# A change to a kernel

A Trainium2 kernel in Tile. Each change is traced through the code before it is run; then its result is given, and at the end why.

## The inputs

From the reference program:

~~~python
D_MODEL = 1024
BATCH = 1
SEQ = 256
DEPTH = 2
CTX_LEN = 256
GRID_W = 64
N_HEADS = 16
HEAD_DIM = D_MODEL // N_HEADS
D_FF = 2816
N_MIXERS = 2
NA_KH_MAX = 8
NA_KW = 16
NA_QC = 16
NA_KBW = 2 * NA_KW
CONV_W = 3
ROPE_BASE = 10000.0
N_MOD = 9
N_NA_LAYERS = (DEPTH + N_MIXERS - 1) // N_MIXERS
N_CONV_LAYERS = DEPTH // N_MIXERS
DN_ALPHA = (2.0 * DEPTH) ** 0.25
DN_BETA = (8.0 * DEPTH) ** -0.25
LN_EPS = 1e-6
kernel_name = "hybrid_natten_shortconv_deepnorm_dit"
_drawn_inputs = setup_inputs
def setup_inputs(seed: int = 0) -> dict:
    key = jax.random.key(seed)
    ks = jax.random.split(key, 16)
    D, F = D_MODEL, D_FF
    def nrm(k, shape, s):
        return jax.random.normal(k, shape, jnp.float32) * s
    return {
        "x": nrm(ks[0], (BATCH, SEQ, D), 1.0),
        "c": nrm(ks[1], (BATCH, D), 1.0),
        "ctx": nrm(ks[2], (BATCH, CTX_LEN, D), 1.0),
        "c_ctx": nrm(ks[3], (D,), 1.0),
        "ada_w": nrm(ks[4], (DEPTH, D, N_MOD * D), 0.5 * D ** -0.5),
        "ada_b": nrm(ks[5], (DEPTH, N_MOD * D), 0.02),
        "ln_g": 1.0 + nrm(ks[6], (DEPTH, 3, D), 0.02),
        "ln_b": nrm(ks[7], (DEPTH, 3, D), 0.02),
        "ffn_w_in": nrm(ks[8], (DEPTH, 2, D, 2 * F), D ** -0.5),
        "ffn_w_out": nrm(ks[9], (DEPTH, 2, F, D), DN_BETA * F ** -0.5),
        "na_w_qkv": nrm(ks[10], (N_NA_LAYERS, D, 3 * D), D ** -0.5),
        "na_w_out": nrm(ks[11], (N_NA_LAYERS, D, D), DN_BETA * D ** -0.5),
        "na_rpb": nrm(ks[12], (N_NA_LAYERS, N_HEADS, 2 * NA_KH_MAX - 1, 2 * NA_KW - 1), 0.1),
        "sc_w_in": nrm(ks[13], (N_CONV_LAYERS, D, 3 * D), D ** -0.5),
        "sc_conv": nrm(ks[14], (N_CONV_LAYERS, CONV_W, D), CONV_W ** -0.5),
        "sc_w_out": nrm(ks[15], (N_CONV_LAYERS, D, D), DN_BETA * D ** -0.5),
    }
def setup_inputs(seed=0):
    import zlib
    import numpy as np
    out = dict(_drawn_inputs(seed))
    spreads = {}
    factors = {'ctx': 200.0, 'ada_b': 4.438, 'na_rpb': 64.0, 'c_ctx': 8.0}
    for name, (base, spread) in spreads.items():
        noise = np.random.default_rng([zlib.crc32(name.encode()), seed]).standard_normal(out[name].shape)
        drawn = base * np.exp(spread * noise) if base else spread * noise
        out[name] = jnp.asarray(drawn.astype(out[name].dtype))
    for name, factor in factors.items():
        out[name] = (out[name] * factor).astype(out[name].dtype)
    return out
~~~

## The kernel

This version passes the check below.

~~~python
from contextlib import ExitStack
from itertools import islice
import concourse.bass as bass
import concourse.tile as tile
from concourse import mybir
from concourse.masks import make_identity
from concourse._compat import with_exitstack
F32 = mybir.dt.float32
F32R = mybir.dt.float32r
AF = mybir.ActivationFunctionType
ALU = mybir.AluOpType
AX = mybir.AxisListType
PSUM = bass.MemoryType.PSUM
P = 128
D = 1024
FF = 2816
KC = D // P
NH = 16
HD = 64
ALPHA = float((2.0 * 2) ** 0.25)
EPS = 1e-6
NP = FF // 256
UK = 2
KU = KC // UK
UN = UK * 512
NACT = 38
S2 = 7
WB = (4, 6, 6)
PB = {"mm": 3, "at": 3, "tp": 2}
W_EARLY = 60
ADA_LATE = 100
LN_EARLY = 60
LEAD = 6
XAT = 1
LN_LAG = 5
G_LAG = 3
@with_exitstack
def backbone_kernel(
    ctx: ExitStack,
    tc: tile.TileContext,
    x, c, ctxt, c_ctx, ada_w, ada_b, ln_g, ln_b,
    ffn_w_in, ffn_w_out, na_w_qkv, na_w_out, na_rpb_rev,
    sc_w_in, sc_conv, sc_w_out, rope_tab, win_mask, out,
):
    nc = tc.nc
    sync = nc.sync
    cp = ctx.enter_context(tc.tile_pool(name="cp", bufs=1))
    wp = ctx.enter_context(tc.tile_pool(name="wp", bufs=3))
    ap = ctx.enter_context(tc.tile_pool(name="ap", bufs=NACT))
    sp = ctx.enter_context(tc.tile_pool(name="sp", bufs=2))
    pp = ctx.enter_context(tc.tile_pool(name="pp", bufs=4, space=PSUM))
    ctx.enter_context(tc.manual_schedule(engines={mybir.EngineType.PE}))
    phase = tc.tile_pool(name="ph0", bufs=1)
    hp = phase.__enter__()
    uid = [0]
    w_early = [0]
    ext = [0, 0]
    ada_late = [0]
    def nm(s):
        uid[0] += 1
        return f"{s}_{uid[0]}"
    def act(dt=F32, s="a"):
        return ap.tile([P, 512], dt, tag="act", name=nm(s))
    def bank(tag, s):
        return pp.tile([P, 512], F32, tag=tag, bufs=PB[tag], name=nm(s))
    def mmb(s="mm", t=0):
        return bank("at" if t % 2 else "mm", s)
    def tpb(s="tp"):
        return bank("tp", s)
    def split(src, hi, lo):
        nc.scalar.activation(hi, src, AF.Copy)
        nc.vector.tensor_tensor(out=lo, in0=src, in1=hi.bitcast(F32), op=ALU.subtract)
    clock = [0]
    waiting = []
    background = [None, 0.0, 0.0]
    class Late:
        def __init__(self, n, fn):
            self.due, self.fn, self.val, self.done = clock[0] + n, fn, None, False
            waiting.append(self)
        def get(self):
            if not self.done:
                self.done = True
                waiting.remove(self)
                self.val = self.fn()
            return self.val
    def settle():
        while waiting:
            waiting[0].get()
    def bg_step():
        with tc.high_priority(offset=-ada_late[0]):
            if next(background[0], 0) == 0:
                background[0] = None
    def tick(n=1):
        clock[0] += n
        for w in [w for w in waiting if w.due <= clock[0]]:
            w.get()
        background[2] += background[1] * n
        while background[0] is not None and background[2] >= 1:
            background[2] -= 1
            bg_step()
    def set_background(gen, rate):
        background[:] = [gen, rate, 0.0]
    def drain():
        while background[0] is not None:
            bg_step()
    def mmu(ps, ops, first, last):
        n = len(ops)
        for i, (lh, ll, rh, rl) in enumerate(ops):
            nc.tensor.matmul(ps, lh, rh, start=first and i == 0, stop=False)
            nc.tensor.matmul(ps, lh, rl, start=False, stop=False)
        for i, (lh, ll, rh, rl) in enumerate(ops):
            nc.tensor.matmul(ps, ll, rh, start=False, stop=last and i == n - 1)
    def wunit(srcs, kn, s):
        raw = wp.tile([P, UN], F32, tag="wr", bufs=WB[0], name=nm(s + "r"))
        ext[1] += 1
        if ext[0] and ext[1] % 4 == 0:
            hi = hp.tile([P, UN], F32R, tag="whx", bufs=2, name=nm(s + "h"))
            lo = hp.tile([P, UN], F32R, tag="wlx", bufs=2, name=nm(s + "l"))
        else:
            hi = wp.tile([P, UN], F32R, tag="wh", bufs=WB[1], name=nm(s + "h"))
            lo = wp.tile([P, UN], F32R, tag="wl", bufs=WB[2], name=nm(s + "l"))
        rv, hv, lv = (t[:, :kn * 512].rearrange("p (a b) -> p a b", a=kn) for t in (raw, hi, lo))
        with tc.high_priority(offset=w_early[0]):
            for src, c in srcs:
                sync.dma_start(rv[:, :, c:c + src.shape[2]], src)
            split(raw[:, :kn * 512], hi[:, :kn * 512], lo[:, :kn * 512])
        return hv, lv
    def wrows(w, r0, n, c0, s):
        src = w[r0:r0 + n * P, c0:c0 + 512].rearrange("(k p) n -> p k n", p=P)
        return wunit([(src, 0)], n, s)
    def wpair(w, u, c0, c1, s):
        if c1 == c0 + 256:
            return wrows(w, u * UK * P, UK, c0, s)
        src = w[u * UK * P:(u + 1) * UK * P, :].rearrange("(k p) n -> p k n", p=P)
        return wunit([(src[:, :, c0:c0 + 256], 0), (src[:, :, c1:c1 + 256], 256)], UK, s)
    ident = cp.tile([P, P], F32, tag="ident", name="ident")
    make_identity(nc, ident)
    lnc = cp.tile([P, 2], F32, tag="lnc", name="lnc")
    nc.gpsimd.memset(lnc[:, 0:1], EPS)
    nc.gpsimd.memset(lnc[:, 1:2], -0.5)
    cst = cp.tile([P, KC, 32], F32, tag="cst", name="cst")
    nc.vector.memset(cst, 0.0)
    warm = cp.tile([1, 1], F32, tag="warm", name="warm")
    nc.gpsimd.memset(warm, 0.0)
    nc.scalar.activation(warm, warm, AF.Silu)
    crow = cp.tile([16, P], F32, tag="crow", name="crow")
    sync.dma_start(crow[0:8], c[0].rearrange("(a b) -> a b", b=P))
    sync.dma_start(crow[8:16], c_ctx.rearrange("(a b) -> a b", b=P))
    pt = tpb("ctp")
    nc.tensor.transpose(pt[:, 0:16], crow, ident[0:16, 0:16])
    nc.scalar.activation(cst[:, :, 0:2], pt[:, 0:16].rearrange("p (v k) -> p k v", v=2), AF.Silu)
    ones = cp.tile([P, 32], F32, tag="ones", name="ones")
    nc.vector.memset(ones, 1.0)
    sel = cp.tile([P, 4], F32, tag="sel", name="sel")
    idv = ident.rearrange("p (o m e) -> p o m e", o=2, m=2)
    nc.vector.tensor_tensor(out=sel.rearrange("p (m v) -> p m v", m=2), in0=idv[:, 0, :, 0:2],
                            in1=idv[:, 1, :, 0:2], op=ALU.add)
    win_sb = cp.tile([P, 64], F32, tag="wmask", name="wmask")
    rope = cp.tile([P, 2, 4, HD], F32, tag="rope", name="rope")
    scr = [tc.dram_tile([2, 9 * D], F32, name=f"scr{i}") for i in range(2)]
    bscr = tc.dram_tile([NH, 64, 7, 64], F32, name="bscr")
    def ada(vecs):
        acc = {}
        for l, m in dict.fromkeys((l, m) for l, m, _ in vecs):
            for k in range(KC):
                w = hp.tile([P, D], F32, tag="ar", bufs=3, name=nm("ar"))
                sync.dma_start(w, ada_w[l, k * P:(k + 1) * P, m * D:(m + 1) * D])
                for i, vec in enumerate(vecs):
                    if vec[:2] != (l, m):
                        continue
                    if k == 0:
                        acc[i] = [hp.tile([P, 512], F32, tag="acc", bufs=4, name=nm("acc")) for _ in range(2)]
                    sc = cst[:, k, vec[2]:vec[2] + 1]
                    for h in range(2):
                        src, a = w[:, h * 512:(h + 1) * 512], acc[i][h]
                        if k == 0:
                            nc.vector.tensor_scalar(a, src, sc, None, op0=ALU.mult)
                        else:
                            nc.vector.scalar_tensor_tensor(out=a, in0=src, scalar=sc, in1=a,
                                                           op0=ALU.mult, op1=ALU.add)
                yield 1
        n = 2 * len(vecs)
        bt = hp.tile([P, 512], F32, tag="adab", name=nm("adab"))
        for i, (l, m, v) in enumerate(vecs):
            sync.dma_start(bt[64 * i:64 * i + 64],
                           bass.AP(ada_b.tensor, ada_b.offset + (l * 9 + m) * D, [[512, 2], [0, 32], [1, 512]]))
        yield 1
        yield 1
        yield 1
        rows = hp.tile([P, 512], F32, tag="adar", name=nm("adar"))
        ps = tpb("ada")
        for i in range(len(vecs)):
            for h in range(2):
                j = 2 * i + h
                nc.tensor.matmul(ps[32 * j:32 * j + 32, :], ones, acc[i][h], start=True, stop=True)
        nc.vector.tensor_tensor(out=rows[:32 * n], in0=ps[:32 * n], in1=bt[:32 * n], op=ALU.add)
        for i, (l, m, v) in enumerate(vecs):
            sync.dma_start(scr[l][v, m * D:(m + 1) * D].rearrange("(a b) -> a b", b=512),
                           rows[64 * i:64 * i + 64:32, :])
        yield 1
    def stream(*groups):
        for g in groups:
            yield from ada(g)
    def row_bc(src, half, s):
        t = act(F32, s)
        sync.dma_start(t, bass.AP(src.tensor, src.offset + half * 512, [[0, P], [1, 512]]))
        return t
    def mod_rows(l, m, s):
        return [row_bc(scr[l][0, m * D:(m + 1) * D], h, s) for h in range(2)]
    def ln_rows(l, i):
        return ([row_bc(ln_g[l, i], h, "lng") for h in range(2)],
                [row_bc(ln_b[l, i], h, "lnb") for h in range(2)])
    def fold_cols(l, v, m, ln):
        r = sp.tile([32, P], F32, tag="mrow", bufs=2, name=nm("mrow"))
        for i, src in enumerate((scr[l][v, (m + 1) * D:(m + 2) * D], scr[l][v, m * D:(m + 1) * D],
                                 ln_g[ln[0], ln[1]], ln_b[ln[0], ln[1]])):
            sync.dma_start(r[8 * i:8 * i + 8], src.rearrange("(a b) -> a b", b=P))
        def rest():
            ps = tpb("mcT")
            nc.tensor.transpose(ps[:, 0:32], r, ident[0:32, 0:32])
            c = sp.tile([P, 6, KC], F32, tag="gcol", bufs=2, name=nm("gcol"))
            nc.vector.tensor_copy(c[:, 0:4].rearrange("p a b -> p (a b)"), ps[:, 0:32])
            nc.vector.scalar_tensor_tensor(out=c[:, 4], in0=c[:, 0], scalar=1.0, in1=c[:, 2], op0=ALU.add, op1=ALU.mult)
            nc.vector.scalar_tensor_tensor(out=c[:, 5], in0=c[:, 0], scalar=1.0, in1=c[:, 3], op0=ALU.add, op1=ALU.mult)
            nc.vector.tensor_tensor(out=c[:, 5], in0=c[:, 5], in1=c[:, 1], op=ALU.add)
            return c[:, 4], c[:, 5]
        return Late(6, rest)
    def residual(ps, xt, gate, wgt, alpha, stats=None):
        t = sp.tile([P, 512], F32, tag="tmp", bufs=3, name=nm("res"))
        nc.vector.scalar_tensor_tensor(out=t, in0=ps, scalar=wgt, in1=gate, op0=ALU.mult, op1=ALU.mult)
        if alpha is None:
            nc.vector.tensor_tensor(out=xt, in0=xt, in1=t, op=ALU.add)
        else:
            nc.vector.scalar_tensor_tensor(out=xt, in0=xt, scalar=alpha, in1=t, op0=ALU.mult, op1=ALU.add)
        if stats is not None:
            nc.vector.bn_stats(stats, xt)
    def stat_tile():
        return sp.tile([P, 2, 6], F32, tag="stats", bufs=6, name=nm("st"))
    def finish_stats(st):
        mv = sp.tile([P, 2], F32, tag="mv", bufs=6, name=nm("mv"))
        nc.vector.bn_aggr(mv, st)
        rs = sp.tile([P, 1], F32, tag="rs", bufs=6, name=nm("rs"))
        nc.gpsimd.tensor_tensor(out=rs, in0=mv[:, 1:2], in1=lnc[:, 0:1], op=ALU.add)
        nc.gpsimd.tensor_tensor(out=rs, in0=rs, in1=lnc[:, 1:2], op=ALU.pow)
        return mv, rs
    def modulated(z, mv, rs, GB, lag):
        for h in range(2):
            nc.vector.tensor_scalar(z[h], z[h], mv[:, 0:1], rs, op0=ALU.subtract, op1=ALU.mult)
        def rest():
            G, B = GB.get()
            res = []
            for h in range(2):
                ps = tpb("hT")
                for k in range(4):
                    nc.tensor.transpose(ps[:, k * P:(k + 1) * P], z[h][:, k * P:(k + 1) * P], ident)
                t = sp.tile([P, 512], F32, tag="s2", bufs=S2, name=nm("h"))
                with tc.high_priority(offset=LN_EARLY):
                    for k in range(4):
                        nc.scalar.activation(t[:, k * P:(k + 1) * P], ps[:, k * P:(k + 1) * P], AF.Identity,
                                             bias=B[:, 4 * h + k:4 * h + k + 1], scale=G[:, 4 * h + k:4 * h + k + 1])
                    hi, lo = act(F32R, "hTh"), act(F32R, "hTl")
                    split(t, hi, lo)
                res.append((hi, lo))
            return res
        return Late(lag, rest)
    def hsl(hT, k):
        hi, lo = hT.get()[k // 4]
        s = (k % 4) * P
        return hi[:, s:s + P], lo[:, s:s + P]
    def lead_in(np):
        r = range(KU)
        o = [(0, 0, u) for u in r] + [(0, 1, u) for u in r[:2]] + [(1, 0, u) for u in r] + [(1, 1, u) for u in r[:2]]
        o += [(t, 1, u) for u in r[2:] for t in range(2)]
        return o + [(t, p, u) for p in range(2, np) for u in r for t in range(2)]
    def panels(cols, w, hTs, order, done, s):
        units, banks = {}, {}
        for t, p, u in order:
            if (p, u) not in units:
                units[p, u] = wpair(w, u, *cols[p], s)
            if (t, p) not in banks:
                banks[t, p] = mmb(s, t)
            hi, lo = units[p, u]
            ops = [(*hsl(hTs[t], UK * u + i), hi[:, i], lo[:, i]) for i in range(UK)]
            mmu(banks[t, p], ops, u == 0, u == KU - 1)
            if u == KU - 1:
                done(p, t, banks.pop((t, p)))
            yield
            tick()
    def run(gen):
        for _ in gen:
            pass
    def gated(func, finish, s):
        part, res = {}, []
        def done(p, t, bk):
            g = sp.tile([P, 256], F32, tag="s2", bufs=S2, name=nm("sil"))
            nc.scalar.activation(g, bk[:, 0:256], func)
            nc.vector.tensor_tensor(out=g, in0=g, in1=bk[:, 256:512], op=ALU.mult)
            part[p, t] = g
            if t == 1:
                def rest():
                    ps = tpb(s)
                    for i in range(2):
                        g = part.pop((p, i))
                        for j in range(2):
                            nc.tensor.transpose(ps[:, j * 256 + i * P:j * 256 + (i + 1) * P], g[:, j * P:(j + 1) * P], ident)
                    return finish(p, ps)
                res.append(Late(G_LAG, rest))
        return done, res
    def order_skew(nu):
        u = [(n, i) for n in range(2) for i in range(nu)]
        o = []
        for i in range(len(u) + LEAD):
            if i < len(u):
                o.append((0, *u[i]))
            if i >= LEAD:
                o.append((1, *u[i - LEAD]))
        return o
    def order_late(nu):
        e = nu - 1
        banks = ((0, 0), (0, 1), (1, 0))
        o = [(t, n, u) for t, n in banks for u in range(e - 1)]
        o += [(t, n, u) for u in (e - 1, e) for t, n in banks]
        return o + [(1, 1, u) for u in range(nu)]
    def out_gemm(w, lhs, nk, order, evac, s, wrow0=0):
        nu = -(-nk // UK)
        units, banks = {}, {}
        for t, n, u in order:
            k0, kn = u * UK, min(UK, nk - u * UK)
            if (n, u) not in units:
                units[n, u] = wrows(w, wrow0 + k0 * P, kn, n * 512, s)
            if (t, n) not in banks:
                banks[t, n] = mmb(s, t)
            hi, lo = units[n, u]
            mmu(banks[t, n], [(*lhs(k0 + i, t), hi[:, i], lo[:, i]) for i in range(kn)], u == 0, u == nu - 1)
            if u == nu - 1:
                with tc.high_priority(offset=LN_EARLY):
                    evac(t, n, banks[t, n])
            yield
            tick()
    w_in, w_out = ffn_w_in[0, 0], ffn_w_out[0, 0]
    ab0 = [hp.tile([P, 512], F32, tag="acc", bufs=4, name=nm("ab0")) for _ in range(2)]
    for h in range(2):
        nc.vector.memset(ab0[h], 0.0)
        sync.dma_start(ab0[h][0:64], bass.AP(ada_b.tensor, ada_b.offset + h * 512, [[D, 2], [0, 32], [1, 512]]))
    xt = []
    for t in range(4):
        if t < 2:
            xt.append([act(F32, "x") for _ in range(2)])
        else:
            big = hp.tile([P, 2, 512], F32, tag="pt", bufs=4, name=nm("xc"))
            xt.append([big[:, 0], big[:, 1]])
    mcol = cp.tile([P, KC, 2, 2], F32, tag="mcol", name="mcol")
    hT0 = []
    def start_quarter(q):
        ps = tpb("ada")
        for k2 in range(KC // 2):
            w = hp.tile([P, D], F32, tag="ar", bufs=3, name=nm("ar")).rearrange("p (k m c) -> p k m c", k=2, m=2)
            for i in range(2):
                k = 2 * k2 + i
                sync.dma_start(w[:, i], bass.AP(ada_w.tensor, ada_w.offset + k * P * 9 * D + q * 256,
                                                [[9 * D, P], [D, 2], [1, 256]]))
            for j in range(4):
                i, m = j // 2, j % 2
                nc.tensor.matmul(ps[32 * j:32 * j + 32, 0:256], cst[:, 2 * k2 + i, :], w[:, i, m, :],
                                 start=(k2 == 0), stop=(k2 == KC // 2 - 1))
            if k2 % 2:
                yield
            if k2 == XAT:
                for t in range(4):
                    src = x[0] if t < 2 else ctxt[0]
                    sync.dma_start(xt[t][q // 2][:, (q % 2) * 256:(q % 2 + 1) * 256],
                                   src[(t % 2) * P:(t % 2 + 1) * P, q * 256:(q + 1) * 256])
        rows = sp.tile([P, 256], F32, tag="s2", bufs=S2, name=nm("rows"))
        nc.vector.tensor_tensor(out=rows, in0=ps[:, 0:256], in1=ab0[q // 2][:, (q % 2) * 256:(q % 2 + 1) * 256], op=ALU.add)
        def xT(k):
            px = tpb("xT")
            for t in range(4):
                nc.tensor.transpose(px[:, t * P:(t + 1) * P], xt[t][k // 4][:, (k % 4) * P:(k % 4 + 1) * P], ident)
            return px
        def mod(k, px):
            t = sp.tile([P, 512], F32, tag="s2", bufs=S2, name=nm("h"))
            for v in range(2):
                nc.vector.tensor_scalar(t[:, v * 256:(v + 1) * 256], px[:, v * 256:(v + 1) * 256],
                                        mcol[:, k, 1, v:v + 1], mcol[:, k, 0, v:v + 1], op0=ALU.mult, op1=ALU.add)
            hi, lo = act(F32R, "h0h"), act(F32R, "h0l")
            split(t, hi, lo)
            hT0.append((hi, lo))
        px = xT(2 * q)
        yield
        pc = tpb("mc")
        for i in range(2):
            nc.tensor.matmul(pc[:, 4 * i:4 * i + 4], rows[:, i * P:(i + 1) * P], sel, start=True, stop=True)
        pv = pc[:, 0:8].rearrange("p (k m v) -> p k m v", k=2, m=2)
        nc.vector.tensor_copy(mcol[:, 2 * q:2 * q + 2, 0, :], pv[:, :, 0, :])
        nc.vector.tensor_scalar(mcol[:, 2 * q:2 * q + 2, 1, :], pv[:, :, 1, :], 1.0, None, op0=ALU.add)
        mod(2 * q, px)
        yield
        mod(2 * q + 1, xT(2 * q + 1))
        yield
    def f0_mm(ps, units, j, z, ks):
        s = slice(z * 256 + j * P, z * 256 + (j + 1) * P)
        for k in ks:
            hi, lo = units[k // UK]
            lh, ll = hi[:, k % UK, s], lo[:, k % UK, s]
            nc.tensor.matmul(ps, lh, hT0[k][0], start=(k == 0), stop=False)
            nc.tensor.matmul(ps, lh, hT0[k][1], start=False, stop=False)
            nc.tensor.matmul(ps, ll, hT0[k][0], start=False, stop=(k == KC - 1))
    def f0_gate(bk):
        t = sp.tile([P, 512], F32, tag="s2", bufs=S2, name=nm("sil0"))
        nc.scalar.activation(t, bk[0], AF.Silu)
        nc.vector.tensor_tensor(out=t, in0=t, in1=bk[1], op=ALU.mult)
        hi, lo = act(F32R, "gh"), act(F32R, "gl")
        split(t, hi, lo)
        return hi, lo
    def w1(p, us=range(KU)):
        return [wpair(w_in, u, p * 256, FF + p * 256, "w1") for u in us]
    def bias_scratch():
        wm = win_sb.unsqueeze(1).to_broadcast([P, 7, 64])
        for h2 in range(NH // 2):
            raw = sp.tile([P, 7, 64], F32, tag="s2", bufs=S2, name=nm("braw"))
            for i in range(2):
                sync.dma_start(raw[64 * i:64 * i + 64],
                               bass.AP(na_rpb_rev.tensor, na_rpb_rev.offset + (2 * h2 + i) * 465 + 4 * 31 - 48,
                                       [[1, 64], [31, 7], [1, 64]]))
            bt = sp.tile([P, 7, 64], F32, tag="s2", bufs=S2, name=nm("bprep"))
            nc.vector.tensor_tensor(out=bt, in0=raw[:, :, ::-1], in1=wm, op=ALU.add)
            sync.dma_start(bscr[2 * h2:2 * h2 + 2].rearrange("h c a b -> (h c) a b"), bt)
    u0, u1 = [], []
    b0 = [[mmb("f0", z) for z in range(2)] for _ in range(2)]
    b1 = [mmb("f0", z) for z in range(2)]
    run(start_quarter(0))
    for q in range(4):
        nxt = start_quarter(q + 1) if q < 3 else iter(())
        u0 += w1(0, [q])
        u1 += w1(1, [q])
        ks = (2 * q, 2 * q + 1)
        for bk, un, j, z in [(b0[j][z], u0, j, z) for j in range(2) for z in range(2)] + [(b1[z], u1, 0, z) for z in range(2)]:
            f0_mm(bk, un, j, z, ks)
            next(nxt, 0)
        run(nxt)
    sync.dma_start(win_sb, win_mask)
    sync.dma_start(rope, rope_tab.rearrange("(t p) a b -> p t a b", p=P))
    w_early[0] = W_EARLY
    set_background(stream([(0, 2, 0), (0, 2, 1)], [(0, 3, 0), (0, 3, 1)], [(0, 4, 0), (0, 4, 1)],
                          [(0, 5, 0), (0, 6, 0)], [(0, 7, 0), (0, 8, 0)], [(1, 0, 0)]), 0.45)
    ada_late[0] = 0
    stats, gates, hTs = {}, [], {}
    GB = None
    parts = ((0, 4), (4, 8), (8, NP))
    for fh, (p0, p1) in enumerate(parts):
        gT = []
        for p in range(p0, p1):
            units = u0 if p == 0 else u1 if p == 1 else w1(p)
            for j in range(2):
                if p == 0:
                    bk = b0[j]
                elif p == 1 and j == 0:
                    bk = b1
                else:
                    bk = []
                    for z in range(2):
                        bk.append(mmb("f0", z))
                        for k in range(0, KC, 2):
                            f0_mm(bk[z], units, j, z, (k, k + 1))
                            tick()
                gT.append(f0_gate(bk))
        if fh == 0:
            bias_scratch()
            for v in range(2):
                big = hp.tile([P, 2, 512], F32, tag="pt", bufs=4, name=nm("gate"))
                sync.dma_start(big.rearrange("p a b -> p (a b)"),
                               bass.AP(scr[0].tensor, scr[0][v, 2 * D:3 * D].offset, [[0, P], [1, D]]))
                gates.append([big[:, 0], big[:, 1]])
            background[1] = 0.4
            ada_late[0] = ADA_LATE
        def evac(t, n, bank, fh=fh):
            if fh < 2:
                residual(bank, xt[t][n], gates[t // 2][n], 0.5, None if fh else ALPHA)
                return
            if n == 0:
                stats[t] = stat_tile()
            residual(bank, xt[t][n], gates[t // 2][n], 0.5, None, stats[t][:, n])
            if n == 1:
                mv, rs = finish_stats(stats[t])
                hTs[t] = modulated(xt[t], mv, rs, GB[t // 2], LN_LAG + (1 if t else 0))
        if fh == 2:
            drain()
            GB = [fold_cols(0, v, 3, (0, 0)) for v in range(2)]
        nk = 2 * (p1 - p0)
        order = [(t, n, u) for n in range(2) for t in range(4) for u in range(nk // UK)]
        run(out_gemm(w_out, lambda k, t: (gT[k][0][:, t * P:(t + 1) * P], gT[k][1][:, t * P:(t + 1) * P]),
                     nk, order, evac, "w2", wrow0=p0 * 256))
    def new_x(l, i):
        lnr = ln_rows(l, i)
        for t in range(2):
            for h in range(2):
                nc.vector.tensor_tensor(out=xt[t][h], in0=xt[t][h], in1=lnr[0][h], op=ALU.mult)
                nc.vector.tensor_tensor(out=xt[t][h], in0=xt[t][h], in1=lnr[1][h], op=ALU.add)
    def sub_end(w, lhs, nk, l, i, gm, wgt, nxt, s, order):
        gate = mod_rows(l, gm, "gate")
        lnr = None if nxt else ln_rows(l, i)
        GB = fold_cols(nxt[0], 0, nxt[1], (l, i)) if nxt else None
        st, hTs = {}, [None, None]
        def evac(t, n, bank):
            if n == 0:
                st[t] = stat_tile()
            residual(bank, xt[t][n], gate[n], wgt, ALPHA, st[t][:, n])
            if n == 1:
                mv, rs = finish_stats(st[t])
                if nxt:
                    hTs[t] = modulated(xt[t], mv, rs, GB, LN_LAG + t)
                else:
                    for h in range(2):
                        nc.vector.scalar_tensor_tensor(out=xt[t][h], in0=xt[t][h], scalar=mv[:, 0:1], in1=lnr[0][h],
                                                       op0=ALU.subtract, op1=ALU.mult)
                    for h in range(2):
                        nc.vector.scalar_tensor_tensor(out=xt[t][h], in0=xt[t][h], scalar=rs, in1=lnr[1][h],
                                                       op0=ALU.mult, op1=ALU.add)
                        sync.dma_start(out[0, t * P:(t + 1) * P, h * 512:(h + 1) * 512], xt[t][h])
        return out_gemm(w, lhs, nk, order, evac, s), hTs, (lambda: new_x(l, i))
    def lhs_T(tl):
        def f(k, t):
            s = (k % 2) * 256 + t * P
            g = tl[k // 2]
            hi, lo = g.get() if isinstance(g, Late) else g
            return hi[:, s:s + P], lo[:, s:s + P]
        return f
    def ffn(hTs, later, l, j, i, gm, nxt):
        def finish(p, ps):
            hi, lo = act(F32R, "gh"), act(F32R, "gl")
            split(ps, hi, lo)
            return hi, lo
        done, gT = gated(AF.Silu, finish, "gT")
        def done2(p, t, bk):
            done(p, t, bk)
            if p == 1 and t == 1:
                later()
        run(panels([(p * 256, FF + p * 256) for p in range(NP)], ffn_w_in[l, j], hTs, lead_in(NP), done2, "w1"))
        drain()
        g, hTs, later = sub_end(ffn_w_out[l, j], lhs_T(gT), 2 * NP, l, i, gm, 0.5, nxt, "w2", order_skew(NP))
        run(g)
        return hTs, later
    def roped(src, t, which, nh):
        n = nh * HD
        C = rope[:, t, 2 * which, :]
        S = rope[:, t, 2 * which + 1, :].rearrange("p (a b e) -> p a b e", a=2, b=2)
        r1 = sp.tile([P, n], F32, tag="s2", bufs=S2, name=nm("r1"))
        r2 = sp.tile([P, n], F32, tag="tmp", bufs=3, name=nm("r2"))
        nc.vector.tensor_tensor(out=r1.rearrange("p (h d) -> p h d", h=nh), in0=src.rearrange("p (h d) -> p h d", h=nh),
                                in1=C.unsqueeze(1).to_broadcast([P, nh, HD]), op=ALU.mult)
        bv = src.rearrange("p (h a b e) -> p h a b e", h=nh, a=2, b=2)
        rv = r2.rearrange("p (h a b e) -> p h a b e", h=nh, a=2, b=2)
        for b in range(2):
            nc.vector.tensor_tensor(out=rv[:, :, :, b, :], in0=bv[:, :, :, 1 - b, :],
                                    in1=S[:, :, b, :].unsqueeze(1).to_broadcast([P, nh, 2, 16]), op=ALU.mult)
        nc.vector.tensor_tensor(out=r1, in0=r1, in1=r2, op=ALU.add)
        return r1
    def bias_tile(h, qt):
        bt = hp.tile([P, 256], F32, tag="bias", bufs=6, name=nm("bias"))
        for i in range(2):
            r = 2 * qt + i
            bias_dma[:] = [sync.dma_start(bt[64 * i:64 * i + 64], bscr[h, :, 3 - r:7 - r, :].rearrange("c a b -> c (a b)"))]
        return bt
    w_qkv = na_w_qkv[0]
    def tile_panel(c0, c1, hl, s, each):
        units = []
        for t, hT in enumerate(hl):
            bk = mmb(s)
            for u in range(KU):
                if t == 0:
                    units.append(wpair(w_qkv, u, c0, c1, s))
                hi, lo = units[u]
                mmu(bk, [(*hsl(hT, UK * u + i), hi[:, i], lo[:, i]) for i in range(UK)], u == 0, u == KU - 1)
                if u == KU - 1:
                    each(t, bk)
                yield
                tick()
    def kv_quarter(g, res):
        krs, v = [], []
        vt = [(act(F32R, "vh"), act(F32R, "vl")) for _ in range(2)]
        def each(t, bk):
            if t < 2:
                krs.append(roped(bk[:, 0:256], t, 1, 4))
            else:
                r1 = sp.tile([P, 256], F32, tag="s2", bufs=S2, name=nm("kc"))
                nc.scalar.activation(r1, bk[:, 0:256], AF.Copy)
                krs.append(r1)
            s = slice((t % 2) * 256, (t % 2) * 256 + 256)
            vh, vl = vt[t // 2]
            split(bk[:, 256:512], vh[:, s], vl[:, s])
            v.append((vh[:, s], vl[:, s]))
        yield from tile_panel(D + g * 256, 2 * D + g * 256, [hTs[t] for t in range(4)], "wkv", each)
        def rest():
            kT = []
            for j in range(2):
                ps = tpb("kT")
                for t in range(4):
                    nc.tensor.transpose(ps[:, t * P:(t + 1) * P], krs[t][:, j * P:(j + 1) * P], ident)
                hi, lo = act(F32R, "kTh"), act(F32R, "kTl")
                split(ps, hi, lo)
                kT.append((hi, lo))
            return kT
        res.append((Late(1, rest), v))
    def q_half(g, res):
        qrs = []
        yield from tile_panel(g * 512, g * 512 + 256, [hTs[0], hTs[1]], "wq", lambda t, bk: qrs.append(roped(bk, t, 0, 8)))
        def rest():
            qT = []
            for j in range(2):
                ps = tpb("qT")
                for i in range(2):
                    for t in range(2):
                        nc.tensor.transpose(ps[:, i * 256 + t * P:i * 256 + (t + 1) * P],
                                            qrs[t][:, (2 * j + i) * P:(2 * j + i + 1) * P], ident)
                hi, lo = act(F32R, "qTh"), act(F32R, "qTl")
                split(ps, hi, lo)
                qT.append((hi, lo))
            return qT
        res.append(Late(2, rest))
    oT = []
    bias_dma = []
    KV, Q = [], []
    def scores(h, qt):
        bt = bias_tile(h, qt)
        S = bank("at", "S")
        hq = h % 8
        p0 = 64 * (h % 2)
        ch = hq // 2
        qh, ql = Q[h // 8].get()[ch // 2]
        qs = slice((ch % 2) * 256 + qt * P, (ch % 2) * 256 + (qt + 1) * P)
        kh, kl = KV[h // 4][0].get()[(h % 4) // 2]
        ps = slice(p0, p0 + 64)
        mmu(S, [(qh[ps, qs], ql[ps, qs], kh[ps, :], kl[ps, :])], True, True)
        nc.vector.tensor_tensor(out=S[:, 0:256], in0=S[:, 0:256], in1=bt, op=ALU.add)
        mx = hp.tile([P, 3], F32, tag="mx", bufs=6, name=nm("mx"))
        nc.vector.tensor_reduce(out=mx[:, 0:1], in_=S, axis=AX.X, op=ALU.max, negate=True)
        pr = hp.tile([P, 512], F32, tag="pr", bufs=3, name=nm("pr"))
        nc.scalar.activation(pr, S, AF.Exp, bias=mx[:, 0:1], accum_out=mx[:, 1:2])
        nc.vector.reciprocal(mx[:, 2:3], mx[:, 1:2])
        nc.scalar.activation(pr, pr, AF.Copy, scale=mx[:, 2:3])
        return pr
    PT = {}
    def probs_T(h, qt, pr):
        if qt == 0:
            PT[h] = [hp.tile([P, 4, 256], F32R, tag="pt", bufs=4, name=nm("pT")) for _ in range(2)]
        pth, ptl = PT[h]
        pt = tpb("PT")
        for k in range(4):
            nc.tensor.transpose(pt[:, k * P:(k + 1) * P], pr[:, k * P:(k + 1) * P], ident)
        split(pt.rearrange("p (k q) -> p k q", k=4), pth[:, :, qt * P:(qt + 1) * P], ptl[:, :, qt * P:(qt + 1) * P])
    def values(h):
        pth, ptl = PT.pop(h)
        p0, hl = 64 * (h % 2), h % 4
        v = KV[h // 4][1]
        o = mmb("o")
        mmu(o[0:64, 0:256], [(*(z[:, hl * 64:(hl + 1) * 64] for z in v[k]), pth[:, k], ptl[:, k]) for k in range(4)], True, True)
        gch = h // 2
        if len(oT) <= gch // 2:
            pool = (lambda s: hp.tile([P, 512], F32R, tag="oT", bufs=6, name=nm(s))) if len(oT) < 3 else (lambda s: act(F32R, s))
            oT.append((pool("oTh"), pool("oTl")))
        oh, ol = oT[gch // 2]
        cs = slice((gch % 2) * 256, (gch % 2) * 256 + 256)
        nc.scalar.activation(oh[p0:p0 + 64, cs], o[0:64, 0:256], AF.Copy)
        nc.vector.tensor_tensor(out=ol[p0:p0 + 64, cs], in0=o[0:64, 0:256], in1=oh[p0:p0 + 64, cs].bitcast(F32),
                                op=ALU.subtract)
    phase.__exit__(None, None, None)
    phase = tc.tile_pool(name="ph1", bufs=1)
    hp = phase.__enter__()
    run(kv_quarter(0, KV))
    run(q_half(0, Q))
    new_x(0, 0)
    def filler():
        yield from kv_quarter(1, KV)
        yield from q_half(1, Q)
        yield from kv_quarter(2, KV)
        yield from kv_quarter(3, KV)
    def last_filler():
        with tc.issue_after(bias_dma[-1].ins):
            gen, nh, lt = sub_end(na_w_out[0], lhs_T(oT), KC, 0, 1, 5, 1.0, (0, 6), "wo", order_late(KU))
        box.extend([nh, lt])
        yield from gen
    box = []
    fill = filler()
    rate = [2.8] * 6 + [3.2] * 8 + [2.2] * 8 + [9.9] * 2 + [1.0] * 12
    credit = 0.0
    steps = [(h, qt) for h in range(NH) for qt in range(2)]
    prs = {}
    LAG = 2
    fin = None
    def fill_some(n):
        for _ in range(n):
            if next(fill, 0) == 0:
                break
    for i in range(len(steps) + LAG + 1):
        if i < len(steps):
            prs[i] = scores(*steps[i])
        credit += rate[min(i, len(rate) - 1)]
        n = int(credit)
        credit -= n
        if i >= 24 and fin is None:
            run(fill)
            fin = last_filler()
            fill = islice(fin, 9)
        fill_some((n + 1) // 2)
        if 0 <= i - LAG < len(steps):
            probs_T(*steps[i - LAG], prs.pop(i - LAG))
        fill_some(n // 2)
        j = i - LAG - 1
        if j >= 0 and steps[j][1] == 1:
            values(steps[j][0])
    run(fill)
    run(fin)
    phase.__exit__(None, None, None)
    hTs, later = box
    phase = tc.tile_pool(name="ph2", bufs=1)
    hp = phase.__enter__()
    ext[0] = 1
    set_background(stream([(1, 1, 0), (1, 2, 0)], [(1, 3, 0)]), 0.35)
    hTs, later = ffn(hTs, later, 0, 1, 2, 8, (1, 0))
    set_background(stream([(1, 4, 0), (1, 5, 0)], [(1, 6, 0)]), 0.35)
    hTs, later = ffn(hTs, later, 1, 0, 0, 2, (1, 3))
    set_background(stream([(1, 7, 0)]), 0.4)
    srow = cp.tile([24, P], F32, tag="srow", name="srow")
    sync.dma_start(srow, sc_conv[0].rearrange("j (k p) -> (j k) p", p=P))
    taps = cp.tile([P, 3, KC], F32, tag="taps", name="taps")
    def taps_rest():
        ps = tpb("scT")
        nc.tensor.transpose(ps[:, 0:24], srow, ident[0:24, 0:24])
        nc.vector.tensor_copy(taps.rearrange("p j k -> p (j k)"), ps[:, 0:24])
    taps_late = Late(8, taps_rest)
    w = sc_w_in[0]
    bT = [None] * 4
    bs = {}
    def conv(n, ps):
        taps_late.get()
        y = sp.tile([P, 512], F32, tag="s2", bufs=S2, name=nm("y"))
        for j in range(2):
            k = 2 * n + j
            u = ps[:, j * 256:(j + 1) * 256]
            yj = y[:, j * 256:(j + 1) * 256]
            nc.vector.tensor_scalar(yj, u, taps[:, 1, k:k + 1], None, op0=ALU.mult)
            nc.vector.scalar_tensor_tensor(out=yj[:, 1:256], in0=u[:, 0:255], scalar=taps[:, 0, k:k + 1],
                                           in1=yj[:, 1:256], op0=ALU.mult, op1=ALU.add)
            nc.vector.scalar_tensor_tensor(out=yj[:, 0:255], in0=u[:, 1:256], scalar=taps[:, 2, k:k + 1],
                                           in1=yj[:, 0:255], op0=ALU.mult, op1=ALU.add)
        nc.vector.tensor_tensor(out=y, in0=y, in1=bT[n].get(), op=ALU.mult)
        hi, lo = act(F32R, "yh"), act(F32R, "yl")
        split(y, hi, lo)
        return hi, lo
    cdone, yT = gated(AF.Copy, lambda p, ps: conv(p - 2, ps), "uT")
    def done(p, t, bk):
        if p >= 2:
            return cdone(p, t, bk)
        b = sp.tile([P, 512], F32, tag="s2", bufs=S2, name=nm("bs"))
        nc.scalar.activation(b, bk, AF.Copy)
        bs[p, t] = b
        if t == 1:
            for j in range(2):
                def rest(j=j):
                    ps = tpb("bT")
                    for i in range(2):
                        for t in range(2):
                            nc.tensor.transpose(ps[:, i * 256 + t * P:i * 256 + (t + 1) * P],
                                                bs[p, t][:, (2 * j + i) * P:(2 * j + i + 1) * P], ident)
                    b = act(F32, "bT")
                    nc.scalar.activation(b, ps, AF.Copy)
                    return b
                bT[2 * p + j] = Late(G_LAG, rest)
            if p == 1:
                later()
    cols = [(0, 256), (512, 768)] + [(D + n * 256, 2 * D + n * 256) for n in range(4)]
    run(panels(cols, w, hTs, lead_in(6), done, "wc"))
    drain()
    set_background(stream([(1, 8, 0)]), 0.35)
    g, hTs, later = sub_end(sc_w_out[0], lhs_T(yT), KC, 1, 1, 5, 1.0, (1, 6), "wo", order_late(KU))
    run(g)
    ffn(hTs, later, 1, 1, 2, 8, None)
    settle()
    phase.__exit__(None, None, None)
_INS = ["x", "c", "ctx", "c_ctx", "ada_w", "ada_b", "ln_g", "ln_b", "ffn_w_in", "ffn_w_out",
        "na_w_qkv", "na_w_out", "na_rpb", "sc_w_in", "sc_conv", "sc_w_out"]
def _shape_constants():
    import numpy as np
    t = np.arange(256)
    inv = 10000.0 ** (-np.arange(16) / 16)
    ar = (t // 64)[:, None] * inv[None]
    ac = (t % 64)[:, None] * inv[None]
    cos = np.stack([np.cos(ar), np.cos(ac)], 1).astype(np.float32)
    sin = np.stack([np.sin(ar), np.sin(ac)], 1).astype(np.float32)
    C = np.stack([cos, cos], 2).reshape(256, 64)
    S = np.stack([-sin, sin], 2).reshape(256, 64)
    q = np.float32(0.125)
    rope = np.stack([C * q, S * q, C, S], 1).astype(np.float32)
    qc = np.arange(64)
    w0 = np.clip(qc - 8, 0, 48)
    ok = (qc[None] >= w0[:, None]) & (qc[None] < w0[:, None] + 16)
    m = np.where(ok, 0.0, -1e30).astype(np.float32)
    return rope, np.concatenate([m, m], 0)
def kernel(**inputs):
    import numpy as np
    import concourse.bacc as bacc
    from concourse.bass_utils import run_bass_kernel_spmd
    nc = bacc.Bacc("TRN2", target_bir_lowering=False, num_devices=1)
    arrays, args = {}, []
    def add(name, a):
        a = np.ascontiguousarray(a)
        arrays[f"in_{name}_dram"] = a
        args.append(nc.dram_tensor(f"in_{name}_dram", a.shape, mybir.dt.from_np(a.dtype), kind="ExternalInput").ap())
    for name in _INS:
        a = np.asarray(inputs[name])
        if name == "na_rpb":
            a = a[0, :, :, ::-1]
        add(name, a)
    rope, mask = _shape_constants()
    add("rope", rope)
    add("mask", mask)
    args.append(nc.dram_tensor("out_0_dram", (1, 256, D), F32, kind="ExternalOutput").ap())
    with tile.TileContext(nc) as tc:
        backbone_kernel(tc, *args)
    r = run_bass_kernel_spmd(nc, [arrays], core_ids=[0])
    return r.results[0]["out_0_dram"]
~~~

## The check

Each version is built for the chip and then run in the instruction-level simulator with its race detector on. The run must end, and the outputs must be finite and agree with the reference within bounds. A version can fail by a data race, a semaphore race, a deadlock, NaN or inf, wrong values, a read of memory that it has not written, or a refusal by the build. The simulator fills memory that was never written with NaN and refuses most reads of bytes that still belong to an earlier tile. Tile gives a tile its slot at its first write; tiles of one tag take their slots in the order in which the code first writes them, while other ready work may be reordered; a deadlock over slots is found when the kernel is built. The race detector takes semaphore waits and drains, with what follows from them, as order. Queue order serves between TensorE's matmuls and transposes, except in the row-tile case below; on another engine it does not order a compute instruction's write after an earlier compute instruction's read, whatever the distance. It also counts as data races, when nothing orders them, two engines on one PSUM bank and 32-partition quadrant, reads included; two matmuls from different row tiles of one tiling mode into one bank and quadrant; and two Pool instructions in which different Q7 cores both read or both write the same 16 partitions, the cores being counted from each operand's start partition. A wait on an engine's compute instruction covers its earlier compute instructions. Most reads of SBUF or PSUM bytes last written under another tensor's name are refused, padding included.

## Change 1, to the kernel above

~~~diff
--- before.py
+++ after.py
@@ -25,13 +25,17 @@
 UN = UK * 512
 NACT = 38
 S2 = 7
-WB = (4, 6, 6)
+WB = (4, 5, 5)
 PB = {"mm": 3, "at": 3, "tp": 2}
 W_EARLY = 60
 ADA_LATE = 100
 LN_EARLY = 60
 LEAD = 6
 XAT = 1
+A_LAG = 3
+A_PRE = 4
+NX_AT = 6
+R0, R1, R2, R3 = 2.8, 3.2, 2.2, 1.0
 LN_LAG = 5
 G_LAG = 3
 @with_exitstack
@@ -113,9 +117,9 @@
     def wunit(srcs, kn, s):
         raw = wp.tile([P, UN], F32, tag="wr", bufs=WB[0], name=nm(s + "r"))
         ext[1] += 1
-        if ext[0] and ext[1] % 4 == 0:
-            hi = hp.tile([P, UN], F32R, tag="whx", bufs=2, name=nm(s + "h"))
-            lo = hp.tile([P, UN], F32R, tag="wlx", bufs=2, name=nm(s + "l"))
+        if ext[0] and ext[1] % 8 in (2, 5, 7):
+            hi = hp.tile([P, UN], F32R, tag="whx", bufs=3, name=nm(s + "h"))
+            lo = hp.tile([P, UN], F32R, tag="wlx", bufs=3, name=nm(s + "l"))
         else:
             hi = wp.tile([P, UN], F32R, tag="wh", bufs=WB[1], name=nm(s + "h"))
             lo = wp.tile([P, UN], F32R, tag="wl", bufs=WB[2], name=nm(s + "l"))
@@ -540,11 +544,15 @@
         g, hTs, later = sub_end(ffn_w_out[l, j], lhs_T(gT), 2 * NP, l, i, gm, 0.5, nxt, "w2", order_skew(NP))
         run(g)
         return hTs, later
+    def rtile(n):
+        if n == 256:
+            return hp.tile([P, n], F32, tag="kr", bufs=8, name=nm("kr"))
+        return sp.tile([P, n], F32, tag="s2", bufs=S2, name=nm("qr"))
     def roped(src, t, which, nh):
         n = nh * HD
         C = rope[:, t, 2 * which, :]
         S = rope[:, t, 2 * which + 1, :].rearrange("p (a b e) -> p a b e", a=2, b=2)
-        r1 = sp.tile([P, n], F32, tag="s2", bufs=S2, name=nm("r1"))
+        r1 = rtile(n)
         r2 = sp.tile([P, n], F32, tag="tmp", bufs=3, name=nm("r2"))
         nc.vector.tensor_tensor(out=r1.rearrange("p (h d) -> p h d", h=nh), in0=src.rearrange("p (h d) -> p h d", h=nh),
                                 in1=C.unsqueeze(1).to_broadcast([P, nh, HD]), op=ALU.mult)
@@ -556,7 +564,7 @@
         nc.vector.tensor_tensor(out=r1, in0=r1, in1=r2, op=ALU.add)
         return r1
     def bias_tile(h, qt):
-        bt = hp.tile([P, 256], F32, tag="bias", bufs=6, name=nm("bias"))
+        bt = hp.tile([P, 256], F32, tag="bias", bufs=4, name=nm("bias"))
         for i in range(2):
             r = 2 * qt + i
             bias_dma[:] = [sync.dma_start(bt[64 * i:64 * i + 64], bscr[h, :, 3 - r:7 - r, :].rearrange("c a b -> c (a b)"))]
@@ -582,7 +590,7 @@
             if t < 2:
                 krs.append(roped(bk[:, 0:256], t, 1, 4))
             else:
-                r1 = sp.tile([P, 256], F32, tag="s2", bufs=S2, name=nm("kc"))
+                r1 = rtile(256)
                 nc.scalar.activation(r1, bk[:, 0:256], AF.Copy)
                 krs.append(r1)
             s = slice((t % 2) * 256, (t % 2) * 256 + 256)
@@ -634,7 +642,7 @@
         nc.vector.tensor_tensor(out=S[:, 0:256], in0=S[:, 0:256], in1=bt, op=ALU.add)
         mx = hp.tile([P, 3], F32, tag="mx", bufs=6, name=nm("mx"))
         nc.vector.tensor_reduce(out=mx[:, 0:1], in_=S, axis=AX.X, op=ALU.max, negate=True)
-        pr = hp.tile([P, 512], F32, tag="pr", bufs=3, name=nm("pr"))
+        pr = hp.tile([P, 512], F32, tag="pr", bufs=4, name=nm("pr"))
         nc.scalar.activation(pr, S, AF.Exp, bias=mx[:, 0:1], accum_out=mx[:, 1:2])
         nc.vector.reciprocal(mx[:, 2:3], mx[:, 1:2])
         nc.scalar.activation(pr, pr, AF.Copy, scale=mx[:, 2:3])
@@ -656,8 +664,8 @@
         mmu(o[0:64, 0:256], [(*(z[:, hl * 64:(hl + 1) * 64] for z in v[k]), pth[:, k], ptl[:, k]) for k in range(4)], True, True)
         gch = h // 2
         if len(oT) <= gch // 2:
-            pool = (lambda s: hp.tile([P, 512], F32R, tag="oT", bufs=6, name=nm(s))) if len(oT) < 3 else (lambda s: act(F32R, s))
-            oT.append((pool("oTh"), pool("oTl")))
+            oT.append([hp.tile([P, 512], F32R, tag="oT", bufs=6, name=nm("oT")) if len(oT) < 3 else act(F32R, "oT")
+                       for _ in range(2)])
         oh, ol = oT[gch // 2]
         cs = slice((gch % 2) * 256, (gch % 2) * 256 + 256)
         nc.scalar.activation(oh[p0:p0 + 64, cs], o[0:64, 0:256], AF.Copy)
@@ -666,9 +674,8 @@
     phase.__exit__(None, None, None)
     phase = tc.tile_pool(name="ph1", bufs=1)
     hp = phase.__enter__()
+    run(q_half(0, Q))
     run(kv_quarter(0, KV))
-    run(q_half(0, Q))
-    new_x(0, 0)
     def filler():
         yield from kv_quarter(1, KV)
         yield from q_half(1, Q)
@@ -681,17 +688,20 @@
         yield from gen
     box = []
     fill = filler()
-    rate = [2.8] * 6 + [3.2] * 8 + [2.2] * 8 + [9.9] * 2 + [1.0] * 12
+    rate = [R0] * 6 + [R1] * 8 + [R2] * 8 + [9.9] * 2 + [R3] * 12
     credit = 0.0
     steps = [(h, qt) for h in range(NH) for qt in range(2)]
     prs = {}
-    LAG = 2
+    LAG = A_LAG
     fin = None
     def fill_some(n):
         for _ in range(n):
             if next(fill, 0) == 0:
                 break
+    fill_some(A_PRE)
     for i in range(len(steps) + LAG + 1):
+        if i == NX_AT:
+            new_x(0, 0)
         if i < len(steps):
             prs[i] = scores(*steps[i])
         credit += rate[min(i, len(rate) - 1)]
~~~

### Trace

1. The hunks, in order.
   - `WB = (4, 5, 5)`: tags `wh` and `wl` go from 6 to 5 slots of 4 KiB. The new constants `A_LAG`, `A_PRE`, `NX_AT`, `R0..R3` appear.
   - `wunit`: three units in eight go to `whx`/`wlx`, which now have 3 slots each (ph2 only).
   - `rtile`: 256-wide K rows move from `s2` to a ph1 tag `kr` with 8 slots of 1 KiB. `bias` goes from 6 to 4 slots and `pr` from 3 to 4.
   - `oT`: a lambda pair becomes a list of two tiles.
   - `q_half(0)` now runs before `kv_quarter(0)`. `new_x(0, 0)` moves to `i == NX_AT`, which is 6.
   - `LAG` goes from 2 to 3, and `fill_some(A_PRE)` runs four filler steps before the loop. The rates keep their values.

2. Space. `wp` loses 2 × 4 = 8 KiB. ph1 gains 8 (`kr`) + 2 (`pr`) − 2 (`bias`) = 8 KiB. ph2 gains 2 × 4 = 8 KiB. ph0 is unchanged. No phase exceeds its former total, so this closes.

3. Unit slots. Could 5 `wh` slots be too few for `w1` in the f0 start? `u0` and `u1` gain one unit each per quarter, 8 in all, and all 8 seem to be held. In part `fh == 0`, `u0` serves j=1 through `b0[1]`, already summed in the quarter loop, and `u1` serves j=1 only later (`elif p == 1 and j == 0`, else new banks from `units`). So `u1`'s four units stay live while `u0`'s units free each quarter. At q=3 the live units are `u1[0..3]` and `u0[3]`: five. That is exactly 5 slots. The first write of `u1[3]` follows that of `u0[3]`, when `u0[0..2]` are already released by earlier matmuls. It fits.

4. `pr`. At trip i, `scores(i)` writes `pr` i, while i−3, i−2 and i−1 are still untransposed. Four slots hold them, since `pr` i−4 was read by `probs_T` in trip i−1. `pt` still holds two heads, because `values` follows `probs_T` by one trip as before. `oT` yields the same tiles: `len(oT)` is tested before the append. These close.

5. `kr`. A quarter writes 4 rows, and the transposes of `Late(1, rest)` come one tick into the next filler part. At most 8 rows are live, so this closes. Operands are SBUF tiles written by VectorE or ScalarE, which is legal.

6. Filler steps by trip. `kv_quarter(1)` is steps 1–16, `q_half(1)` is 17–24 and `kv_quarter(2)` is 25–40. `A_PRE` gives 4 before the loop. Cumulative steps after each trip: i=0: 6; 1: 9; 2: 12; 3: 15; 5: 20; 6: 23 or 24 by float rounding; 7: 27; 8: 30; 9: 33; 10: 36; 11: 39 or 40. The former schedule reached four fewer at each trip.

7. The `act` tag has 38 slots. Live at the loop's start: `xt[0..1]` 4, `hTs` 16 (four row tiles × four), Q0 4, KV0 8, in all 32. The v pairs of KV1 (steps 4 and 12) make 36. `kT0[0]` serves heads 0 and 1 and is released after `scores` of i=3, leaving 34. The kT of KV1 fires at step 18 in trip 5: 34 + 4 = 38, exactly full.

8. Does `new_x` at i=6 then block? `ln_rows` asks for 4 `act` tiles with none free. `scores` of i=6 and i=7 need no such row, and after i=7 head 3 is finished: `kT0[1]` (2) and Q0's first pair (2) are released. The four rows get slots, the VectorE work reads them, and they free again: 34. No cycle arises here. `qT` of Q1 is made by `Late(2, rest)` at step 27, in trip 7: 34 + 4 = 38, full again.

9. What is held then? `xt` 4, `hTs` 16 (needed through `kv_quarter(3)`), v of KV0 4, KV1 8, the second pair of Q0 2, Q1 4: total 38. The next releases are `kT1[0]`, after `scores` of head 5, qt 1 (i=11), and v of KV0, after `values(3)`. With `j = i - LAG - 1` and `LAG = 3`, `values(3)` (j=7) is in trip 11. Nothing in trips 8, 9 or 10 releases an `act` slot: those trips score heads 4 and 5, and `values(2)` frees only its `pt` tiles.

10. Who asks for `act` in between? `each(0, bk)` of `kv_quarter(2)` at step 28 (trip 8): `split(bk[:, 256:512], vh[:, s], vl[:, s])` makes the first write of a new v pair. It must wait for trip 11. Until then its bank `bk = mmb(s)` stays occupied, in tag `mm`, which has 3 banks. Panel t=1 (steps 29–32, trips 8 and 9) writes the same v pair, so its bank is held too.

11. Is the third bank enough? `mm` first writes in code order: t0 (step 25, trip 7), `values(1)` (end of trip 7), t1 (step 29, trip 8), t2 (step 33, second fill of trip 9), `values(2)` (j=5, end of trip 9). `values(1)` frees its bank, since it drains into `oT` tiles of `hp`. t2 takes that bank and needs steps 34–36 of trip 10 to finish. `values(2)` then asks for a fourth bank: `o = mmb("o")`. t0 and t1 wait for `act`, and t2 waits for later TensorE work.

12. Can TensorE go round it? `tc.manual_schedule(engines={mybir.EngineType.PE})` puts TensorE in hand-written order, so `scores` of i=10 and 11 and `values(3)` come after `values(2)`. The chain is: `values(2)` waits for a bank of t0 or t1, those wait for v slots, and the slots wait for `scores(5,1)` or `values(3)`, behind `values(2)`. The cycle is closed. The rounding at trip 6 does not matter: the total after trip 9 is 4 + floor(29.6) = 33 either way.

13. Cross-check of the count with the former constants. `values(2)` was in trip 8 and `values(3)` in trip 10, and step 28 fell in trip 9, step 33 in trip 11. Banks in trip 10 were t0, t1 and the one for `values(3)`, which released v of KV0. That fits in three banks, so the same accounting leaves the former order free of a cycle. The extra lag and the four early steps remove that margin together.

14. Remaining places. The `new_x` rewrite of `xt` lands before `last_filler` (i=24) reads it through `residual`. The `whx` split of units keeps at least the former number of slots in ph2 (8 in all). Nothing earlier fails.

15. Weighing. The slot cycle in trip 9 comes from fixed code order and counts, not from timing. It would be found when the kernel is built, before any value or race can matter. The one assumption is that TensorE keeps code order, which the manual schedule names. The forecast is a deadlock over `mm` banks and `act` slots.

Verdict before the run: it deadlocks (chance of passing: 10 in 100).

### Result

The version deadlocked.

~~~text
DeadlockException: Deadlock detected!
Tile wkvh_832_4402 (needed by I-4406, InstActivation from kernel.py::75) is waiting for a slot of tag 'wh' of pool 'wp' (bufs=5); all of that tag's slots are held by wkvh_757_4041, wkvh_763_4063, wkvh_772_4094, wkvh_780_4136, wkvh_823_4371.
Tile wor_949_4958 (needed by I-4961, InstDMACopy from kernel.py::129) is waiting for a slot of tag 'wr' of pool 'wp' (bufs=4); all of that tag's slots are held by wkvr_831_4401, wkvr_835_4421, wkvr_842_4448, wor_940_4924.
Tile vh_751_4035 (needed by I-4154, InstActivation from kernel.py::75) is waiting for a slot of tag 'act' of pool 'ap' (bufs=38); all of that tag's slots are held by hTh_561_3161, hTh_565_3175, hTh_573_3225, hTh_577_3239, hTh_591_3299, hTh_595_3313, hTh_608_3364, hTh_612_3378, hTl_562_3162, hTl_566_3176, hTl_574_3226, hTl_578_3240, hTl_592_3300, hTl_596_3314, hTl_609_3365, hTl_613_3379, kTh_713_3872, kTh_716_3881, kTl_714_3873, kTl_717_3882, qTh_631_3451, qTh_766_4080, qTh_769_4089, qTl_632_3452, qTl_767_4081, qTl_770_4090, vh_616_3406, vh_618_3408, vh_648_3580, vh_650_3582, vl_617_3407, vl_61 [cut]
Tile bias_854_4508 (needed by I-4509, InstDMACopy from kernel.py::570) is waiting for a slot of tag 'bias' of pool 'ph1' (bufs=4); all of that tag's slots are held by bias_797_4241, bias_803_4284, bias_813_4351, bias_838_4434.
Tile o_796_4226 (needed by I-4227, InstMatmult from kernel.py::113) is waiting for a slot of tag 'mm' of pool 'pp' (bufs=3); all of that tag's slots are held by wkv_755_4039, wkv_784_4156, wkv_795_4219.
If the tiles on a line above must be live at the same time, raise bufs= for their tag or give some of them another tag.
  line 828, in kernel: with tile.TileContext(nc) as tc:
~~~

## Trying a fix

Steps 8 to 12 of the trace found it: `vh_751` waits for `act`, so `wkv_755` and `wkv_784` keep their `mm` banks, `wkv_795` takes the third, and `o_796` of `values(2)` finds none. The fourth early filler step pulls `wkv_795` before `o_796`.

~~~diff
--- before.py
+++ after.py
@@ -34,5 +34,5 @@
 XAT = 1
 A_LAG = 3
-A_PRE = 4
+A_PRE = 3
 NX_AT = 6
 R0, R1, R2, R3 = 2.8, 3.2, 2.2, 1.0
~~~

Trip 9 now ends after 3 + 29 = 32 filler steps, so step 33 follows `values(2)`, and step 37 follows `scores` 11, which frees `kT1[0]` for the first v pair. `values(3)` then gets a bank and frees four rows; step 41 comes later. Space is unchanged. The margin is one step, and the kT of KV2 must share `tp` until step 44 frees hT rows; a later hidden cycle is the main risk. Chance of passing: 84 in 100.

The patched version passed the check.

The run confirms that one early filler step fewer is enough with `A_LAG = 3` kept; the patched version was not run on a chip. It cures the fault for the check by changing the order in which the code takes banks, and gives up one of four early steps. The forecast's one-step margin holds: `A_PRE = 4` failed. Its step 44 is two steps late: step 42 already makes the last read of the first half of `hTs[0]`, and the two rows freed there are the two that the second kT pair of KV2 lacks.

## Why change 1 failed

The deciding rule is the slot rule that the message prints, a tile waiting while all of its tag's slots are held, joined with code order on TensorE from `tc.manual_schedule`. Before the change, LAG 2 without early steps protected these lines: `values(3)` stood in trip 10, before the t2 bank of trip 11, so a third bank was free for it.

On a chip. The build stops while the instructions are being ordered, so no program exists and nothing reaches a chip.

The trace in hindsight. The verdict before the run was right, and steps 9 to 12 decided it.

Step 7 is false in "Live at the loop's start ... in all 32": step 4 of the filler lies inside `fill_some(A_PRE)`, so the first v pair of KV1 makes it 34. The later 36, 34 and 38 hold.

Step 13's "The extra lag and the four early steps remove that margin together" overstates. By its own accounting, four early steps at LAG 2 put step 33 in trip 9 and `values(3)` in trip 10, before `scores` of i=11, which closes a cycle without the extra lag (not run). The patched version passes with the extra lag and three early steps.

Step 12 rested on the meaning of `manual_schedule`, whose code is not printed; both results agree with it.

To carry over. When filler work is moved earlier, or its consumers later, on an engine kept in code order, count trip by trip the slots of every shared tag, and check that each slot's releasing instruction does not stand behind one waiting for a bank or other slot that the blocked work holds.
